# A change to a kernel

A Trainium2 kernel in raw Bass. Each change is traced through the code before it is run; then its result is given, and at the end why.

## The inputs

From the reference program:

~~~python
D_MODEL = 1024
BATCH = 1
SEQ = 1024
DEPTH = 1
SB_HEADS = 8
SB_HEAD_DIM = D_MODEL // SB_HEADS
SB_WIDTH = SB_HEADS * SB_HEAD_DIM
SB_BLOCK = 128
HG_HEADS = 8
HG_KEY_DIM = 128
HG_VAL_DIM = D_MODEL // HG_HEADS
HG_KEY_WIDTH = HG_HEADS * HG_KEY_DIM
HG_VAL_WIDTH = HG_HEADS * HG_VAL_DIM
HG_CHUNK = 64
N_BRANCHES = 2
RMS_EPS = 1e-6
IN_WIDTHS = (SB_WIDTH, SB_WIDTH, SB_WIDTH, SB_WIDTH,
             HG_KEY_WIDTH, HG_KEY_WIDTH, HG_VAL_WIDTH, HG_VAL_WIDTH,
             N_BRANCHES * D_MODEL)
IN_WIDTH = sum(IN_WIDTHS)
kernel_name = "hybrid_stickbreak_hgrn2_gated"
_drawn_inputs = setup_inputs
def setup_inputs(seed: int = 0) -> dict:
    key = jax.random.key(seed)
    ks = jax.random.split(key, 11)
    f32 = jnp.float32
    x = jax.random.normal(ks[0], (BATCH, SEQ, D_MODEL), f32)
    norm_g = 1.0 + 0.02 * jax.random.normal(ks[1], (DEPTH, D_MODEL), f32)
    w_in = jax.random.normal(ks[2], (DEPTH, D_MODEL, IN_WIDTH), f32) * D_MODEL ** -0.5
    b_gate = 0.1 * jax.random.normal(ks[3], (DEPTH, N_BRANCHES * D_MODEL), f32)
    lb_logits = 0.5 * jax.random.normal(ks[4], (DEPTH + 1, HG_HEADS, HG_KEY_DIM), f32)
    hg_norm_g = 1.0 + 0.02 * jax.random.normal(ks[5], (DEPTH, HG_HEADS, HG_VAL_DIM), f32)
    w_sb_proj = jax.random.normal(ks[6], (DEPTH, SB_WIDTH, D_MODEL), f32) * SB_WIDTH ** -0.5
    w_hg_proj = jax.random.normal(ks[7], (DEPTH, HG_VAL_WIDTH, D_MODEL), f32) * HG_VAL_WIDTH ** -0.5
    w_out = jax.random.normal(ks[8], (DEPTH, D_MODEL, D_MODEL), f32) * D_MODEL ** -0.5
    final_norm_g = 1.0 + 0.02 * jax.random.normal(ks[9], (D_MODEL,), f32)
    return {"x": x, "norm_g": norm_g, "w_in": w_in, "b_gate": b_gate, "lb_logits": lb_logits,
            "hg_norm_g": hg_norm_g, "w_sb_proj": w_sb_proj, "w_hg_proj": w_hg_proj,
            "w_out": w_out, "final_norm_g": final_norm_g}
def setup_inputs(seed=0):
    import zlib
    import numpy as np
    out = dict(_drawn_inputs(seed))
    spreads = {}
    factors = {'norm_g': 4.786,
     'b_gate': 4.224,
     'lb_logits': 3.246,
     'hg_norm_g': 8.0,
     'final_norm_g': 2.849}
    for name, (base, spread) in spreads.items():
        noise = np.random.default_rng([zlib.crc32(name.encode()), seed]).standard_normal(out[name].shape)
        drawn = base * np.exp(spread * noise) if base else spread * noise
        out[name] = __import__('jax').numpy.asarray(drawn.astype(out[name].dtype))
    for name, factor in factors.items():
        out[name] = (out[name] * factor).astype(out[name].dtype)
    return out
~~~

## The kernel

This version passes the check below. Parts that the changes do not touch are left out, as marked.

~~~python
from contextlib import ExitStack
import concourse.bass as bass
from concourse import mybir
F32 = mybir.dt.float32
F32R = mybir.dt.float32r
I32 = mybir.dt.int32
ACT = mybir.ActivationFunctionType
ALU = mybir.AluOpType
P = 128
D = 1024
S = 1024
KT = D // P
NT = S // P
HEADS = 8
HALF = S // 2
# ... lines 16 to 40 left out
N_GATE_PANELS = 2 * D // P
N_GATE_PAIRS = N_GATE_PANELS // 2
N_PAIRS = N_HEAD_PAIRS + N_GATE_PAIRS
POINTS = 4 * PRODUCTS
PAIR_POINTS = 2 * PRODUCTS
QK_AT = {0: 0, 2: 1, 4: 2, 6: 3, 8: 4, 11: 5, 14: 6, 17: 7}
TURN_AT = {4: (0, 0), 6: (1, 0), 8: (2, 0), 10: (3, 0), 12: (4, 0), 13: (4, 1), 15: (5, 0), 16: (5, 1),
           18: (6, 0), 19: (6, 1), 21: (7, 0), 22: (7, 1)}
PV_AT = {6: 0, 8: 1, 10: 2, 12: 3, 14: 4, 17: 5, 20: 6, 23: 7}
FINISH_AT = {13: 0, 23: 1}
HIGH_AT = {19: 0, 22: 1, 25: 2}
V_AT, I_AT = 1, 5
HG_AT = {1: 0, 3: 1, 6: 3, 9: 4, 12: 5, 15: 6, 17: 7, 19: 8, 21: 9, 23: 11, 26: 12}
OSB_FETCHED = {(1, 3): (0,), (2, 3): (2, 3), (3, 1): (1,), (3, 5): (4,), (4, 3): (5,), (7, 3): (6, 7)}
OSB_TIMES_Z = {2: (0,), 3: (2, 3), 4: (1,), 5: (4,), 6: (5,), 7: (6, 7)}
OSB_GATED = {3: (0,), 4: (2, 3), 5: (1,), 6: (4,), 7: (5, 6, 7)}
OSB_ORDER = (0, 2, 3, 1, 4, 5, 6, 7)
OUT_PANEL0 = KT
N_HG_PAIRS = KT // 2
BRANCH_SUMS = (P5, P6, P7, P3)
# ... lines 61 to 67 stand in the diff
    return j if j < 4 else 4 + 2 * (j - 4) + part
TURNS = 12
def turned_first(j, part):
    return j >= 4 and part == 0
def score_banks(j):
    n_banks = 1 if j < 4 else 2
    return 4 + (j % 2 if j < 4 else 0), n_banks, (j + 1) * P // n_banks
def need(engine, semaphore, value):
    if isinstance(value, int) and value <= 0:
        return
    engine.wait_ge(semaphore, value)
def products_before(n, s):
    if isinstance(n, int) and n == 0:
        return PRODUCTS
    if isinstance(n, int) and n == 1:
        return {P2: PRODUCTS + 2, P3: PRODUCTS + 2, P4: 2 * PRODUCTS, P6: PRODUCTS}.get(s, 1)
    return PRODUCTS * n + s + 1
def build(nc, x, norm_g, w_in, b_gate, lb_logits, hg_norm_g, w_sb, w_hg, w_out, final_g, out):
    ctx = ExitStack()
    with ctx:
        def sem(name):
            return ctx.enter_context(nc.semaphore(name))
        KB = 1024
# ... lines 91 to 95 left out
        a_hi = [place(f"a_hi{s}", s * OPERAND, [QUAD, HALF], F32R) for s in range(PRODUCTS)]
        a_lo = [place(f"a_lo{s}", s * OPERAND + 8 * KB, [QUAD, HALF], F32R) for s in range(PRODUCTS)]
        raw_a11 = place("raw_a11", P7 * OPERAND, [QUAD, HALF])
        raw_s3 = place("raw_s3", P7 * OPERAND + 8 * KB, [QUAD, HALF])
        raw_a21 = place("raw_a21", P5 * OPERAND, [QUAD, HALF])
        raw_s1 = place("raw_s1", P5 * OPERAND + 8 * KB, [QUAD, HALF])
        raw_s2 = place("raw_s2", P6 * OPERAND + 8 * KB, [QUAD, HALF])
        a21_hi = place("a21_hi", P3 * OPERAND, [QUAD, HALF], F32R)
        a21_lo = place("a21_lo", P3 * OPERAND + 8 * KB, [QUAD, HALF], F32R)
        W = PRODUCTS * OPERAND
# ... lines 106 to 120 left out
        u2 = place("u2", block_at(0), [HALF])
        u3 = place("u3", block_at(0) + 2 * KB, [HALF])
# ... lines 123 to 144 left out
        pair_hi = place("pair_hi", block_at(11), [HALF], F32R)
        pair_raw = place("pair_raw", block_at(11) + 2 * KB, [HALF])
        pair_lo = place("pair_lo", block_at(11) + 2 * KB, [HALF], F32R)
# ... lines 148 to 158 left out
        left_ss = place("left_ss", at + 192, [NT])
        rstd = place("rstd", at + 224, [NT])
# ... lines 161 to 163 left out
        x_tok = place("x_tok", block_at(3), [NT, D])
        small_rows = place("small_rows", block_at(11) + 512, [P])
        first_b = {rows_panel: [place(f"first_b{i}_{part}", block_at(at_block) + j * 2 * KB, [QUAD, P], F32R) for j, part in enumerate(("hi", "lo"))]
                   for i, (rows_panel, at_block) in enumerate((((0, 0), 0), ((1, 0), 15), ((1, 1), 12)))}
        raw_a12 = place("raw_a12", block_at(13), [QUAD, HALF])
        raw_s4 = raw_a12
        first_out = place("first_out", block_at(1), [4, HALF])
        square_dump = place("square_dump", block_at(16), [D])
        gate_out = [place("gate_out0", block_at(1), [S]), place("gate_out1", block_at(2), [S])]
        def own_tile(e, part):
            return block_at(5 + 2 * e + part) if e < 6 else (2 * (e - 6) + part) * BLOCK
# ... lines 175 to 181 left out
        gate_in = place("gate_in", block_at(0), [2, HALF])
        gate_next = place("gate_next", 108 * KB, [2, HALF])
        og_first = place("og_first", block_at(1), [2, QUAD, HALF])
        og_second = place("og_second", 16 * KB, [2, QUAD, HALF])
# ... lines 186 to 189 left out
        og_hi = {s: place(f"og_hi{s}", hi, [QUAD, HALF], F32R) for s, (hi, lo) in og_at.items()}
        og_lo = {s: place(f"og_lo{s}", lo, [QUAD, HALF], F32R) for s, (hi, lo) in og_at.items()}
        og_raw = {s: place(f"og_raw{s}", og_at[s][1], [QUAD, HALF]) for s in (P6, P7, P5, P3)}
        og_raw.update({P1: og_first[:, 0, :, :], P2: og_second[:, 0, :, :], P4: og_second[:, 1, :, :]})
        og_a21 = og_first[:, 1, :, :]
        hg_u2 = place("hg_u2", 8 * KB, [HALF])
        hg_u3 = place("hg_u3", 10 * KB, [HALF])
        def y_tile(e, part):
            return own_tile(e, part) if e < KT - 1 else 64 * KB + part * BLOCK
# ... lines 199 to 205 left out
        x_again = [place(f"x_again{i}", block_at(1 + i) if i < 4 else (i * 4) * KB, [D]) for i in range(NT)]
        hg_raw = [w_raw, place("hg_raw1", block_at(15), [2, KT, P]), w_raw, place("hg_raw3", 0, [2, KT, P])]
        res = [place(f"res{i}", W + (8 + 4 * i) * KB if i < NT - 1 else 104 * KB, [D]) for i in range(NT)]
        fg = place("fg", 108 * KB, [D])
        last_dump = place("last_dump", block_at(0), [HALF])
# ... lines 211 to 216 left out
        banks = ctx.enter_context(nc.psum_tensor("banks", [P, 8, HALF], F32))
# ... lines 218 to 316 left out
        panel_ready = sem("panel_ready")
        panel_done = sem("panel_done")
        gate_loaded = [sem("gate_loaded0"), sem("gate_loaded1")]
        next_loaded = [sem("next_loaded0"), sem("next_loaded1")]
        hg_ahead = sem("hg_ahead")
        gated = sem("gated")
        y_stored = [sem("y_stored0"), sem("y_stored1")]
        y_back = [sem(f"y_back{e}") for e in range(KT)]
        block_gated = sem("block_gated")
        y_made = sem("y_made")
        y_hi_ready = sem("y_hi_ready")
        y_ready = sem("y_ready")
        x_again_in = sem("x_again_in")
        fg_in = sem("fg_in")
        out_done = sem("out_done")
        res_ready = sem("res_ready")
        res_ss = sem("res_ss")
        left_done = sem("left_done")
        left_mean = sem("left_mean")
# ... lines 336 to 341 stand in the diff
            return t[:, b * HALF:(b + 1) * HALF]
        def quarter(t, i):
            return t[:, i * S // 4:(i + 1) * S // 4]
        def flat(t):
            return t[:, :, :].rearrange("p k n -> p (k n)")
        def part_of(b, s):
            return b[:, s, :, :].rearrange("p k e -> p (k e)")
        def raw_block(rows, panel, raw=w_raw):
            return raw[:, panel, rows * QUAD:(rows + 1) * QUAD, :].rearrange("p k e -> p (k e)")
        def gate_raw(g):
            return (w_raw, w_loaded, 32 * (N_HEAD_PAIRS + g // 2)) if g % 2 == 0 else (w_other, other_loaded, 32 * (g // 2 + 1))
        def by_rows(w):
            return w.rearrange("(k p) e -> p k e", p=P)
        def osb_loads(e):
            return osb_in[e], 32
        def ohg_loads(i):
            return ohg_in[i % 2], 32 * (i // 2 + 1)
        def ohg_tile(e):
            return (og_first if e < QUAD else og_second)[:, :, e % QUAD, :]
# ... lines 361 to 388 left out
        def second_weights(rows, panel):
            s = {(0, 0): P2, (1, 0): P3, (0, 1): P4}.get((rows, panel))
            return first_b[0, 0] if s is None else (b_hi[:, s, :, :], b_lo[:, s, :, :])
# ... lines 392 to 394 left out
        def out_bank(g):
            return banks[:, OUT_BANKS[g % 8], :]
# ... lines 397 to 401 left out
        def _(sp):
# ... lines 403 to 413 left out
            def load_head_pair(h, pair):
                load_pair(4 * h + pair, [group * D + h * P for group in HEAD_PAIRS[pair]])
            def load_gate_pair(g):
# ... lines 417 to 423 left out
                for i in range(2):
                    column = GATES * D + (2 * g + i) * P
# ... lines 426 to 432 left out
            def store_z(h, pair, dst):
                sp.wait_ge(block_taken, 5 * (4 * h + pair) + 4)
                sp.dma_start(dst[h], z_out[:, :]).then_inc(z_stored, 16)
# ... lines 436 to 447 left out
            def load_panel(t, source, first):
# ... lines 449 to 454 left out
                sp.dma_start(w_raw[:, t % 2, :, :],
                             by_rows(source)[:, :, bass.ds(first, P)]).then_inc(panel_loaded[t % 2], 16)
# ... lines 457 to 460 left out
            for i in range(2):
                sp.dma_start(w_raw[:, i, :, :], by_rows(w_in[0])[:, :, HEAD_PAIRS[0][i] * D:HEAD_PAIRS[0][i] * D + P]).then_inc(first_panel[i], 16)
# ... lines 463 to 501 left out
            def load_hg_pair(n):
# ... lines 503 to 507 left out
                for c in range(2):
                    first = (2 * i + c) * P
                    sp.dma_start(hg_raw[i][:, c, :, :], by_rows(w_hg[0])[:, :, first:first + P]).then_inc(hg_in[i], 16)
# ... lines 511 to 543 left out
                    load_y(4)
                    load_y(5)
                if i == 2:
                    load_panel(out_panel(0), w_out[0], 0)
                    load_panel(out_panel(1), w_out[0], P)
                if i == 3:
                    sp.wait_ge(raw_sum, 4 * (N_PAIRS + 4))
                    load_y(6)
                    load_y(7)
                    load_panel(out_panel(2), w_out[0], 2 * P)
                    load_panel(out_panel(3), w_out[0], 3 * P)
                for j in range(4 * i + 2, min(4 * i + 6, 4 * N_HG_PAIRS)):
                    load_gate(j)
            sp.wait_ge(product_done, PRODUCTS * (N_PAIRS + N_HG_PAIRS))
            for i in range(NT):
                sp.dma_start(x_again[i][:, :], x[0, i * P:(i + 1) * P, :]).then_inc(x_again_in, 16)
            sp.dma_start(fg[:, :], final_g.rearrange("(a n) -> a n", a=1).broadcast_to([P, D])).then_inc(fg_in, 16)
            for e in range(4, KT):
                load_panel(out_panel(e), w_out[0], e * P)
# ... lines 563 to 569 stand in the diff
            pool.wait_ge(const_made, 1)
            nc.gpsimd.affine_select(out=ident[:, :], in_=ident[:, :], compare_op=ALU.not_equal, fill=1.0,
                                    base=0, pattern=[[-1, P]], channel_multiplier=1).then_inc(const_made, 1)
            nc.gpsimd.memset(mean_w[:, :].bitcast(F32), 1.0 / P).then_inc(const_made, 1)
            nc.gpsimd.memset(level_mask[:, :, :], 1.0).then_inc(const_made, 1)
            nc.gpsimd.memset(spared[:, :], 0.0).then_inc(const_made, 1)
            pool.wait_ge(const_made, SPARED_MADE - 1)
            nc.gpsimd.affine_select(out=spared[:, :], in_=spared[:, :], compare_op=ALU.is_gt, fill=1.0,
                                    base=0, pattern=[[-1, P]], channel_multiplier=1).then_inc(const_made, 1)
            made = SPARED_MADE
            for level in range(MASKED):
                size = 1 << level
                pairs = P // 2 // size
                if size == 2:
                    view = level_mask[:, level, :].rearrange("p (b i) -> p b i", b=size)
                    nc.gpsimd.affine_select(out=view, in_=view, compare_op=ALU.is_ge, fill=0.0, base=0,
                                            pattern=[[-1, size], [-2 * size, pairs]], channel_multiplier=1).then_inc(const_made, 1)
                    made += 1
                    pool.wait_ge(const_made, made)
# ... lines 589 to 601 left out
            def tt(dst, a, b, op):
                return nc.gpsimd.tensor_tensor(dst, a, b, op)
# ... lines 604 to 621 left out
            for i, (rows, panel) in enumerate(FIRST_BLOCKS):
# ... lines 623 to 626 left out
            for k in range(QUAD):
                pool.wait_ge(a_ready, k + 1)
                pool.wait_ge(xn_ready, QUAD + k + 1)
                tt(raw_a11[:, k, :], a_hi[P1][:, k, :].bitcast(F32), a_lo[P1][:, k, :].bitcast(F32), ALU.add).then_inc(a_back, 1)
# ... lines 631 to 636 left out
            for i, (rows, panel) in enumerate(FIRST_BLOCKS[:3]):
                second_low(rows, panel, i + 1)
            pool.wait_ge(a_ready, KT)
            tt(flat(raw_a12), flat(a_hi[P2]).bitcast(F32), flat(a_lo[P2]).bitcast(F32), ALU.add).then_inc(a_back, 1)
            pool.wait_ge(first_rows_done, 1)
            second_low(*FIRST_BLOCKS[3], 4)
            def prepare(n, raw=w_raw, loaded=w_loaded, count=None):
                pool.wait_ge(loaded, 32 * n if count is None else count)
# ... lines 645 to 706 left out
        def _(act):
            def copy(dst, src):
                return nc.scalar.activation(dst, src, ACT.Copy)
            act.wait_ge(const_made, IDENT_MADE)
            nc.scalar.activation(square_dump[:, 0:P], ident[:, :], ACT.Sqrt).then_inc(ss_done, 1)
            def norm_tiles(first, n):
                for i in range(first, first + n):
                    act.wait_ge(x_in[i], 16)
                    act.wait_ge(ss_done, i + 1)
                    nc.scalar.activation(square_dump[:, :], x_tok[:, i, :], ACT.Square,
                                         accum_out=rstd[:, i:i + 1]).then_inc(ss_done, 1)
                    act.wait_ge(ss_done, i + 2)
                    nc.scalar.activation(rstd[:, i:i + 1], rstd[:, i:i + 1], ACT.Sqrt, scale=1.0 / D, bias=EPS).then_inc(rms_x, 1)
# ... lines 720 to 734 left out
            def split(n, s, raw=w_raw, loaded=w_loaded, count=None):
                if made_by(s):
                    act.wait_ge(raw_sum, 4 * n + made_by(s))
                else:
                    act.wait_ge(loaded, 32 * n if count is None else count)
                act.wait_ge(product_done, products_before(n - 1, s))
                copy(part_of(b_hi, s), raw_operand(s, raw)).then_inc(hi_ready, 1)
            def first_high(k):
                act.wait_ge(xT_done, k + 1)
                nc.scalar.activation(a_hi[P1 if k < QUAD else P2][:, k % QUAD, :], xT_bank(k), ACT.Copy,
                                     scale=ng[:, k:k + 1]).then_inc(a_hi_ready, 1)
            def second_high(k):
                act.wait_ge(xT_done, KT + k + 1)
                hi = a21_hi if k < QUAD else a_hi[P4]
                nc.scalar.activation(hi[:, k % QUAD, :], xT_bank(KT + k), ACT.Copy, scale=ng[:, k:k + 1]).then_inc(a2_hi_ready, 1)
# ... lines 750 to 777 left out
            def second_tile(k):
                act.wait_ge(xT_done, KT + k + 1)
                nc.scalar.activation(raw_a21[:, k, :], xT_bank(KT + k), ACT.Copy, scale=ng[:, k:k + 1]).then_inc(a_raw_ready, 1)
# ... lines 781 to 817 left out
            def take_c11(n, dst):
                copy(halfs(dst, 0), pair_bank(n, P1)).then_inc(first_taken, 1)
# ... lines 820 to 840 left out
            def take_tokens(dst, done):
                for g, bank in enumerate((attended, turned)):
                    act.wait_ge(tok_done, done + (g + 1))
                    copy(dst[:, 4 * g:4 * g + 4, :].rearrange("p t e -> p (t e)"), bank).then_inc(tok_ready, 1)
            def take_turned(h, j, part):
                g = turn_group(j, part)
                first = 4 * part
                n = min(4, j + 1 - first)
                act.wait_ge(wtr_done, 12 * h + g + 1)
                need(act, pv_done, 8 * h + j)
                nc.scalar.activation(wT[:, first:first + n, :].rearrange("p t e -> p (t e)"), turned[:, 0:n * P],
                                     ACT.Identity, scale=-1.0, bias=1.0).then_inc(wT_ready, 1)
            def sigmoids(h, j):
# ... lines 854 to 857 left out
                bank, n_banks, m = score_banks(j)
                score = banks[:, bank:bank + n_banks, 0:m]
                def keys(t):
                    return t[:, S - n:S].rearrange("p (c m) -> p c m", c=n_banks)
                nc.scalar.activation(keys(kappa[j % 2]), score, ACT.Sigmoid, scale=-SB_SCALE).then_inc(sig_done, 1)
# ... lines 863 to 865 left out
            def attend_hg(a, u):
                if u in (6, 7):
# ... lines 868 to 871 left out
                    for first in range(0, P, 2 * size):
                        last = copy(chunks[first:first + size, :, first + size:first + 2 * size],
                                    half[first:first + size, :, first // 2:first // 2 + size])
                    last.then_inc(hs_copied, 1)
                if u == 8:
                    act.wait_ge(ktr_done, a + 1)
                    act.wait_ge(decayed, 8 * a + 8)
                    for cols in (slice(0, HALF), slice(HALF, S - P)):
                        copy(forget[:, cols], hb[:, cols]).then_inc(kt_ready, 1)
                if u == 11:
                    act.wait_ge(ho_done, a + 1)
                    for b in range(2):
                        nc.scalar.activation(halfs(scT, b), halfs(hb, b), ACT.Square).then_inc(sq_done, 1)
                        nc.scalar.activation(halfs(sq_hi, b), halfs(hb, b), ACT.Square).then_inc(sq_hi_ready, 1)
                if u == 12:
                    act.wait_ge(hn_done, a + 1)
                    for b in range(2):
                        nc.scalar.activation(halfs(scT, b), (turned, attended)[b], ACT.Sqrt, bias=EPS).then_inc(rms_done, 1)
            def high_part(h, i):
                hi, raw, made = ((qk_hi, scT, 1), (pair_hi, pair_raw, 2), (quad_hi, quad_raw, 4))[i]
                act.wait_ge(product_made, 4 * h + made)
                nc.scalar.activation(hi[:, :], raw[:, :], ACT.Copy, scale=float(P)).then_inc(part_hi, 1)
            def first_half(h, attend):
                a = h - 1
                for u in range(POINTS):
# ... lines 897 to 899 left out
                    if u == 9:
                        act.wait_ge(product_done, PRODUCTS * n + P2 + 1)
                        need(act, sb_stored, 16 * h)
                        take_c11(pair, q_raw)
                    if u == PAIR_POINTS + 9:
                        act.wait_ge(product_done, PRODUCTS * n + P2 + 1)
                        need(act, tok_done, 4 * h)
# ... lines 907 to 916 left out
            def second_half(h):
                for u in range(POINTS):
# ... lines 919 to 923 left out
                    if u == 9:
                        act.wait_ge(product_done, PRODUCTS * n + P2 + 1)
                        need(act, hg_stored, 16 * h)
# ... lines 927 to 940 left out
                    if u == 13:
# ... lines 942 to 944 left out
                        nc.scalar.activation(forget[:, :], forget[:, :], ACT.Identity, scale=one_m_lb[:, bass.ds(h, 1)],
                                             bias=lb[:, bass.ds(h, 1)]).then_inc(forget_ready, 1)
                        act.wait_ge(forget_ready, h + 1)
                        nc.scalar.activation(hk[:, :], forget[:, :], ACT.Identity, scale=-1.0, bias=1.0).then_inc(hk_ready, 1)
                    if u == 15:
                        act.wait_ge(block_taken, 5 * (4 * h + 2) + 5)
                        act.wait_ge(first_taken, 4 * h + 3)
                        need(act, hg_norm, h)
# ... lines 953 to 959 left out
            def make_gate(g, i, cols, src):
                return nc.scalar.activation(gate_out[i][:, cols], src, ACT.Sigmoid, bias=bg[:, 2 * g + i:2 * g + i + 1])
            def finish_gate(g):
                act.wait_ge(block_taken, 5 * (N_HEAD_PAIRS + g) + 5)
                make_gate(g, 0, slice(HALF, S), gate_out[0][:, HALF:S]).then_inc(gate_made[0], 1)
# ... lines 965 to 977 left out
            def ohg_sigmoid(i):
                act.wait_ge(*ohg_loads(i))
                need(act, ohg_step, 2 * (i - 2) + 2)
# ... lines 981 to 1007 left out
            for g in range(N_GATE_PAIRS):
# ... lines 1009 to 1011 left out
                for p in range(PAIR_POINTS):
# ... lines 1013 to 1020 left out
                    if p == 9:
# ... lines 1022 to 1026 left out
                        make_gate(g, 0, slice(0, HALF), pair_bank(n, P1)).then_inc(first_taken, 1)
                    if p == 12:
                        act.wait_ge(block_taken, 5 * n + 4)
                        make_gate(g, 1, slice(0, S), gate_out[1][:, :]).then_inc(gate_made[1], 1)
# ... lines 1031 to 1064 left out
            for t in range(KT):
                need(act, panel_done, 2 * t)
# ... lines 1067 to 1106 left out
                    if i > 0 and p == 2:
                        y_high(4 * i - 1)
                    following = {6: P1, 7: P7, 9: P6, 10: P5, 11: P2, 12: P3}
                    if p in following and not last_pair:
                        hg_split(n + 1, following[p])
                    if last_pair and p in (4, 5, 9, 11):
                        e = (4, 5, 9, 11).index(p)
                        act.wait_ge(product_done, PRODUCTS * n + (P6 if e < 2 else P7) + 1)
                        split_panel(out_panel(e), out_weights(e)[0])
                    if p in (10, 12, 13):
                        y_high(4 * i + (10, 12, 13).index(p))
            y_high(4 * N_HG_PAIRS - 1)
            act.wait_ge(product_done, PRODUCTS * (N_PAIRS + N_HG_PAIRS))
            for e in range(4, KT):
                split_panel(out_panel(e), out_weights(e)[0])
            for i in range(NT):
                act.wait_ge(res_ready, i + 1)
                need(act, left_done, i)
# ... lines 1125 to 1136 stand in the diff
            def tt(dst, a, b, op):
                return v.tensor_tensor(dst, a, b, op)
            def scale_x(first, n):
                for i in range(first, first + n):
                    dve.wait_ge(rms_x, i + 1)
                    v.reciprocal(rstd[:, i:i + 1], rstd[:, i:i + 1]).then_inc(rstd_ready, 1)
                    dve.wait_ge(rstd_ready, i + 1)
                    v.tensor_scalar(x_tok[:, i, :], x_tok[:, i, :], rstd[:, i:i + 1], None, ALU.mult).then_inc(xn_ready, 1)
            def low_part(s, k, g, made):
                dve.wait_ge(a_hi_ready, made)
                v.scalar_tensor_tensor(out=a_lo[s][:, k % QUAD, :], in0=xT_bank(g), scalar=ng[:, k:k + 1],
                                       in1=a_hi[s][:, k % QUAD, :].bitcast(F32), op0=ALU.mult, op1=ALU.subtract).then_inc(a_ready, 1)
            def second_low(k):
                dve.wait_ge(a2_hi_ready, k + 1)
                hi, lo = (a21_hi, a21_lo) if k < QUAD else (a_hi[P4], a_lo[P4])
                v.scalar_tensor_tensor(out=lo[:, k % QUAD, :], in0=xT_bank(KT + k), scalar=ng[:, k:k + 1],
                                       in1=hi[:, k % QUAD, :].bitcast(F32), op0=ALU.mult, op1=ALU.subtract).then_inc(a2_ready, 1)
            def from_bank(dst, k, other, op):
                return v.scalar_tensor_tensor(out=dst[:, k % QUAD, :], in0=xT_bank(KT + k), scalar=ng[:, k:k + 1],
                                              in1=other[:, k % QUAD, :], op0=ALU.mult, op1=op)
# ... lines 1157 to 1182 left out
            for k in range(QUAD, KT):
                dve.wait_ge(s3_made, k - QUAD + 1)
                from_bank(raw_s2, k, raw_s3, ALU.add).then_inc(s2_made, 1)
            for k in range(QUAD, KT):
                dve.wait_ge(a_raw_ready, k - QUAD + 1)
                from_bank(raw_s1, k, raw_a21, ALU.add).then_inc(s1_made, 1)
# ... lines 1189 to 1199 left out
            def take(n, taken, products, dst, bank, other):
# ... lines 1201 to 1203 left out
                tt(dst, bank, other, ALU.add).then_inc(block_taken, 1)
# ... lines 1205 to 1209 left out
            def take_c22(pair, n, h=None):
                second = {QK_PAIR: k_raw, VZ_PAIR: z_out, QF_PAIR: forget, IZ_PAIR: z_out}
                if pair < GATE_PAIR:
                    dst = second[pair]
                else:
                    dst = gate_out[1]
                if pair == VZ_PAIR:
                    need(dve, z_stored, 32 * h)
                if pair == IZ_PAIR:
                    dve.wait_ge(z_stored, 32 * h + 16)
                take(n, 2, P5 + 1, halfs(dst, 1), pair_bank(pair if pair < GATE_PAIR else n, P5), u3[:, :])
            def take_c12(pair, n):
                dst = (k_raw, z_out, forget, z_out, gate_out[1])[pair]
                take(n, 3, P3 + 1, halfs(dst, 0), pair_bank(pair if pair < GATE_PAIR else n, P3), u2[:, :])
            def take_c21(pair, n, h=None):
                dst = (q_raw, turn_in, hq, turn_in, gate_out[0])[pair]
                if pair == QK_PAIR:
                    need(dve, sb_stored, 16 * h)
                if pair == VZ_PAIR:
                    need(dve, tok_done, 4 * h)
                if pair == QF_PAIR:
                    need(dve, hg_stored, 16 * h)
                if pair == IZ_PAIR:
                    dve.wait_ge(pv_done, 8 * h + 8)
                take(n, 4, P4 + 1, halfs(dst, 1), pair_bank(pair if pair < GATE_PAIR else n, P4), u2[:, :])
# ... lines 1235 to 1240 left out
            def weigh(h, j):
# ... lines 1242 to 1244 left out
                last = v.tensor_tensor_scan(own, own, spared[:, ::-1], 1.0, ALU.mult, ALU.max)
                if j:
# ... lines 1247 to 1249 left out
                    last = v.tensor_tensor_scan(others, others, others, kappa[j % 2][:, S - P:S - P + 1], ALU.mult, ALU.min)
# ... lines 1251 to 1259 left out
            def grow(m):
# ... lines 1261 to 1266 left out
                tt(q_odd, q_odd, even.broadcast_to([P, pairs, size]), ALU.mult).then_inc(grown, 1)
                tt(k_even, k_even, odd.broadcast_to([P, pairs, size]), ALU.mult).then_inc(grown, 1)
                return even, odd
            def multiply_totals(a, m, even, odd):
                dve.wait_ge(grown, 14 * a + 2 * m)
                total = chunk_total[:, :].unsqueeze(2) if m == LEVELS else even
                tt(total, even, odd, ALU.mult).then_inc(decayed, 1)
            def product(out_, q, k):
                tt(out_, q, k, ALU.mult).then_inc(product_made, 1)
            def low_products(h, i):
                hi, lo, raw = ((qk_hi, qk_lo, scT), (pair_hi, pair_lo, pair_raw), (quad_hi, quad_lo, quad_raw))[i]
                dve.wait_ge(part_hi, 3 * h + i + 1)
                v.scalar_tensor_tensor(out=lo[:, :], in0=raw[:, :], scalar=float(P), in1=hi[:, :].bitcast(F32),
                                       op0=ALU.mult, op1=ALU.subtract).then_inc(sums_ready, 1)
            def make_hq(h):
                dve.wait_ge(hq_sig, h + 1)
                tt(hq[:, :], hq[:, :], scT[:, :], ALU.mult).then_inc(hq_ready, 1)
            def prepare_scores(h):
# ... lines 1285 to 1287 left out
                tt(hq[:, :], hq[:, :], forget[:, :], ALU.mult).then_inc(decayed, 1)
# ... lines 1289 to 1301 left out
            def take_quads(a, b, bank, taken):
                dst = halfs(scT, b).rearrange("p (n i f) -> p n i f", n=NT // 2, f=4)[:, :, :, 2:4]
                src = bank.rearrange("p (key n i query) -> p key n i query", key=2, n=NT // 2, query=2)
                for key in range(2):
                    dve.wait_ge(const_made, CONSTANTS)
                    dve.wait_ge(hs_taken, TAKEN * a + (taken + key))
                    v.copy_predicated(dst, level_mask[:, 1, :].bitcast(I32).rearrange("p (key i) -> p key i", key=2)[:, key, :]
                                      .unsqueeze(1).unsqueeze(3).broadcast_to([P, NT // 2, P // 4, 2]),
                                      src[:, key]).then_inc(hs_taken, 1)
            def take_scores(a):
                for n in range(1, 5):
                    dve.wait_ge(hs_done, TAKEN * a + n)
                tt(scT[:, :].rearrange("p (n t) -> p n t", n=NT), hb.rearrange("p (n t) -> p n t", n=NT),
                   ident[:, :].unsqueeze(1).broadcast_to([P, NT, P]), ALU.mult).then_inc(hs_taken, 1)
# ... lines 1316 to 1327 left out
            def take_level(a, u, between=None):
# ... lines 1329 to 1332 left out
                if between is not None:
# ... lines 1334 to 1336 left out
                if size < 32:
                    dve.wait_ge(const_made, CONSTANTS)
                    dve.wait_ge(hs_taken, TAKEN * a + TAKEN_AT.get(u - 1, 6))
                    for first in range(0, P, 32):
                        rows = slice(first, first + 32)
                        last = v.copy_predicated(chunks[rows, :, rows].rearrange("p n (i two b) -> p n i two b", two=2, b=size)[:, :, :, 1, :],
                                                 level_mask[rows, u - 1, first // 2:first // 2 + 16].bitcast(I32).rearrange("p (i b) -> p i b", b=size)
# ... lines 1344 to 1347 left out
            def carry_states(a):
                dve.wait_ge(kv_done, a + 1)
                dve.wait_ge(decayed, 8 * a + 8)
                for n in range(NT - 1):
# ... lines 1352 to 1354 left out
                    else:
                        dve.wait_ge(state_step, 7 * a + n)
                        v.scalar_tensor_tensor(out=new, in0=hk[:, (n - 1) * P:n * P], scalar=chunk_total[:, n:n + 1],
                                               in1=kv, op0=ALU.mult, op1=ALU.add).then_inc(state_step, 1)
            def take_output(a):
# ... lines 1360 to 1362 left out
                for b in range(2):
                    v.tensor_scalar(halfs(hq, b), halfs(hb, b), hgn[:, bass.ds(a, 1)], None, ALU.mult).then_inc(on_done, 1)
# ... lines 1365 to 1367 left out
            def normalize(a):
                dve.wait_ge(recip_done, 4 * a + 4)
                dve.wait_ge(on_done, 2 * a + 2)
                tt(hq[:, :], hq[:, :], scT[:, :], ALU.mult).then_inc(hg_norm, 1)
            def first_half(h, n, pairs, attend):
                a = h - 1
                qk = pairs[0] == QK_PAIR
                parts = [(pair if pair < GATE_PAIR else i) for i, pair in enumerate(pairs)]
# ... lines 1376 to 1447 left out
            v.tensor_scalar(one_m_lb[:, :], lb[:, :], -1.0, 1.0, ALU.mult, ALU.add).then_inc(lb_step, 1)
# ... lines 1449 to 1455 left out
            def osb_multiply(e):
                dve.wait_ge(*osb_loads(e))
                tt(osb_raw[e][:, :], osb_raw[e][:, :], osb_z[e][:, :], ALU.mult).then_inc(osb_times_z, 1)
            def osb_gate(e):
                dve.wait_ge(osb_sig_done, OSB_ORDER.index(e) + 1)
                tt(osb_raw[e][:, :], osb_raw[e][:, :], osb_z[e][:, :], ALU.mult).then_inc(osb_gated, 1)
# ... lines 1462 to 1464 left out
            def gate_ohg(i):
                raw = ohg_tile(OHG_ORDER[i])
                dve.wait_ge(*ohg_loads(i))
                tt(raw, raw, both(z_in[i % 2]), ALU.mult).then_inc(ohg_step, 1)
                dve.wait_ge(ohg_step, 2 * i + 1)
                dve.wait_ge(ohg_sig_done, i + 1)
                tt(raw, raw, both(og_sig[i % 2]), ALU.mult).then_inc(ohg_step, 1)
            def branch_sums(s):
                dve.wait_ge(ohg_step, 2 * KT)
                if s == P5:
                    a, b, op = og_a21, og_raw[P4], ALU.add
# ... lines 1476 to 1544 left out
            def gate_sb(t, b):
# ... lines 1546 to 1548 left out
                need(dve, y_stored[b], 16 * t)
                tt(halfs(ysb_out, b), pj[b], into[:, b, :], ALU.mult).then_inc(gated, 1)
# ... lines 1551 to 1564 left out
            def y_part(i, product, other):
# ... lines 1566 to 1568 left out
                bank = y_bank(j)
                dve.wait_ge(product_done, PRODUCTS * n + product + 1)
                if other is None:
                    dve.wait_ge(gate_loaded[i % 2], 16 * (HG_GATES + i // 2 + 1))
                    tt(bank, pair_bank(n, product), gate_in[:, i % 2, :], ALU.mult).then_inc(first_taken, 1)
                    dve.wait_ge(first_taken, n + 1)
                else:
                    taken = 5 * n + {0: 2, 2: 3, 3: 4}[j]
                    dve.wait_ge(block_taken, taken)
                    tt(bank, pair_bank(n, product), other[:, :], ALU.add).then_inc(block_taken, 1)
                    dve.wait_ge(block_taken, taken + 1)
                    dve.wait_ge(gate_loaded[i % 2], 16 * (HG_GATES + i // 2 + 1))
                    tt(bank, bank, gate_in[:, i % 2, :], ALU.mult).then_inc(block_gated, 1)
                    dve.wait_ge(block_gated, 3 * (i // 4) + {0: 1, 2: 2, 3: 3}[j])
                dve.wait_ge(y_back[e], 16)
                tt(bank, bank, halfs(y_in[e], half), ALU.add).then_inc(y_made, 1)
# ... lines 1585 to 1588 left out
            for i in range(N_HG_PAIRS):
                n = N_PAIRS + i
                dve.wait_ge(p1_copied, n + 1)
                take(n, 0, P6 + 1, hg_u2[:, :], pair_bank(n, P6), hg_u3[:, :])
                if i == 0:
                    branch_low(P4)
                else:
                    y_low(4 * i - 1)
                take(n, 1, P7 + 1, hg_u3[:, :], pair_bank(n, P7), hg_u2[:, :])
                y_part(4 * i, P5, hg_u3)
                y_part(4 * i + 1, P2, None)
                y_low(4 * i)
                y_part(4 * i + 2, P3, hg_u2)
                y_low(4 * i + 1)
                y_part(4 * i + 3, P4, hg_u2)
                y_low(4 * i + 2)
            y_low(4 * N_HG_PAIRS - 1)
            dve.wait_ge(x_again_in, 16 * NT)
            def last_norm(i):
# ... lines 1608 to 1622 stand in the diff
                if g >= NT:
                    last_norm(i)
        @block.tensor
        def _(pe):
            mm = nc.tensor.matmul
            pe.wait_ge(const_made, IDENT_MADE)
            for i in range(24):
                nc.tensor.transpose(banks[:, KT - 1, i % 4 * P:(i % 4 + 1) * P], ident[:, :], ident[:, :])
            def turn_x(tile, k):
                return nc.tensor.transpose(xT_bank(KT * (tile // 4) + k)[:, tile % 4 * P:(tile % 4 + 1) * P],
                                           x_tok[:, tile, k * P:(k + 1) * P], ident[:, :])
            def multiply(bank, s, ks, opens):
                for k in ks:
                    for z, (w, t) in enumerate(((b_hi, a_hi), (b_hi, a_lo), (b_lo, a_hi))):
                        last = mm(bank, w[:, s, k, :], t[s][:, k, :], start=opens and k == 0 and z == 0,
                                  stop=k == QUAD - 1 and z == 2, skip_group_check=not opens)
                return last
            def product_waits(n, s):
                if s == P1:
                    pe.wait_ge(w_ready, PRODUCTS * n + 1)
                if s == P6:
                    pe.wait_ge(w_ready, PRODUCTS * n + SPLITS_BEFORE[P6])
                    need(pe, first_taken, n)
                if s == P7:
                    pe.wait_ge(w_ready, PRODUCTS * n + SPLITS_BEFORE[P7])
                    need(pe, block_taken, 5 * (n - 1) + 4)
# ... lines 1649 to 1670 left out
            def turn_tokens(src):
                for bank, first in ((attended, 0), (turned, 4)):
                    for i in range(4):
                        last = nc.tensor.transpose(tile(bank, i), tile(src, first + i), ident[:, :])
                    last.then_inc(tok_done, 1)
            def scores(h, j):
                if j == 0:
                    pe.wait_ge(qk_split, 2 * h + 2)
                    need(pe, on_done, 2 * h)
                elif j > 1:
                    pe.wait_ge(sig_done, 8 * h + (j - 1 if j < 4 else j))
                bank, n_banks, m = score_banks(j)
                for c in range(n_banks):
                    for z, (q, k) in enumerate(((q_hi, k_hi), (q_hi, k_lo), (q_lo, k_hi))):
                        last = mm(banks[:, bank + c, 0:m], tile(q, j), k[:, c * m:(c + 1) * m], start=z == 0, stop=z == 2)
                last.then_inc(qk_done, 1)
            def turn(h, j, part):
                g = turn_group(j, part)
# ... lines 1689 to 1691 left out
                need(pe, wT_ready, TURNS * h + g)
                n = (j + 1) * P
                for i in range(4 * part, min(4 * part + 4, j + 1)):
# ... lines 1695 to 1705 left out
            def attend_hg(a, u):
                def sum_up(bank, hi, lo):
                    mm(bank, mean_w[:, :], hi, start=True, stop=False)
                    return mm(bank, mean_w[:, :], lo, start=False, stop=True)
# ... lines 1710 to 1723 left out
                if 3 <= u <= LEVELS:
# ... lines 1725 to 1728 left out
                    for n in range(NT):
                        if size >= 32:
                            for first in range(0, P, 2 * size):
                                keys = slice(n * P + first, n * P + first + size)
                                queries = slice(keys.stop, keys.stop + size)
                                column = n * 64 + first // 2
                                last = mm(half[first:first + size, column:column + size], hk[:, keys], hq[:, queries],
                                          start=True, stop=True)
                        else:
                            for first in range(0, P, 32):
                                odd = tile(hq, n)[:, first:first + 32].rearrange("p (i two b) -> p i two b", two=2, b=size)[:, :, 1, :]
                                last = mm(half[first:first + 32, n * 16:(n + 1) * 16].rearrange("p (i b) -> p i b", b=size),
                                          tile(hk, n)[:, first:first + 32], odd, start=True, stop=True)
# ... lines 1742 to 1762 left out
                if u == 12:
                    pe.wait_ge(sq_split, 2 * a + 2)
                    for b, bank in enumerate((turned, attended)):
                        mm(bank, mean_w[:, :], halfs(sq_hi, b), start=True, stop=False)
                        last = mm(bank, mean_w[:, :], halfs(sq_lo, b), start=False, stop=True)
# ... lines 1768 to 1773 left out
            def turn_values(h):
                pe.wait_ge(v_made, 2 * h + 2)
                need(pe, rms_done, 2 * h)
# ... lines 1777 to 1813 left out
            def first_block(tokens, panel, k, weights=first_weights, bank=None):
                bank = banks[:, panel if bank is None else bank, :]
# ... lines 1816 to 1820 left out
                for z, (w, t) in enumerate(((hi, h_hi), (hi, h_lo), (lo, h_hi))):
                    last = mm(bank, w[:, k % QUAD, :], t[:, k % QUAD, :], start=k == 0 and z == 0, stop=k == KT - 1 and z == 2,
# ... lines 1823 to 1862 left out
            for i, ((tokens, panel), bank) in enumerate(SECOND_BLOCKS.items()):
# ... lines 1864 to 1869 left out
                for k in range(KT):
                    last = first_block(tokens, panel, k, second_weights, bank)
# ... lines 1872 to 1884 left out
            def branch_tile(b, c, k):
                for z, (w, o) in enumerate(((w_hi, osb_hi), (w_hi, osb_lo), (w_lo, osb_hi))):
# ... lines 1887 to 1900 left out
                pe.wait_ge(osb_split, max(OSB_ORDER.index(i) for i in range(k + 1)) + 1)
                for b in range(2):
                    last = branch_tile(b, 0, k)
                    if k == KT - 1:
                        last.then_inc(panel_done, 1)
            branch_panel(1, 1)
            for t in range(2, KT):
                branch_panel(t, t % 2)
            for i in range(N_HG_PAIRS):
                n = N_PAIRS + i
                for s in range(PRODUCTS):
                    product_waits(n, s)
                    if i == 0:
                        pe.wait_ge(branch_ready, s + 1)
                        if s in (P1, P6):
                            pe.wait_ge(gated, 2 * KT - 1 + s)
                    for k in range(QUAD):
                        for z, (w, t) in enumerate(((hg_b_hi, og_hi), (hg_b_hi, og_lo), (hg_b_lo, og_hi))):
# ... lines 1919 to 1928 stand in the diff
                    for z, (y, w) in enumerate(((y_hi, hi), (y_lo, hi), (y_hi, lo))):
                        last = mm(dst, tile(y[k], i), w[:, first:first + n, k, :], start=k == 0 and z == 0, stop=k == KT - 1 and z == 2)
                return last
            pe.wait_ge(block_taken, 5 * (N_PAIRS + N_HG_PAIRS - 1) + 1)
            pe.wait_ge(first_taken, N_PAIRS + N_HG_PAIRS)
            pe.wait_ge(panel_ready, OUT_PANEL0 + 2)
            for g in range(2):
                out_group(g, 0, 2, g == 0)
            pe.wait_ge(panel_ready, OUT_PANEL0 + 4)
            for g in range(2):
                out_group(g, 2, 2).then_inc(out_done, 1)
            for g in range(2, 2 * NT):
                if g == NT // 2:
                    pe.wait_ge(y_ready, 2 * KT)
# ... lines 1943 to 1949 stand in the diff
    import concourse.bacc as bacc
    from concourse.bass_utils import run_bass_kernel_spmd
    nc = bacc.Bacc("TRN2", target_bir_lowering=False, num_devices=1, dynamic_dma_scratch_size=1024)
    arrays = {f"in_{name}": np.ascontiguousarray(inputs[name]) for name in _INS}
    args = [nc.dram_tensor(name, a.shape, mybir.dt.from_np(a.dtype), kind="ExternalInput").ap() for name, a in arrays.items()]
    out = nc.dram_tensor("out", (1, S, D), F32, kind="ExternalOutput").ap()
    build(nc, *args, out)
    r = run_bass_kernel_spmd(nc, [arrays], core_ids=[0])
    return r.results[0]["out"]
~~~

## The check

Each version is built for the chip and then run in the instruction-level simulator with its race detector on. The run must end, and the outputs must be finite and agree with the reference within bounds. A version can fail by a data race, a semaphore race, a deadlock, NaN or inf, wrong values, a read of memory that it has not written, or a refusal by the build. The simulator fills memory that was never written with NaN and refuses most reads of bytes that still belong to an earlier tile.

## Change 1, to the kernel above

~~~diff
--- before.py
+++ after.py
@@ -61,7 +61,8 @@
 OHG_ORDER = (4, 5, 6, 7, 0, 1, 2, 3)
 Y_BLOCKS = ((1, 1), (0, 0), (1, 0), (0, 1))
 OUT_BANKS = (0, 1, 4, 5, 2, 6, 3, 7)
-NORM_PIECES = [(i, slice(0, D)) for i in range(NT - 1)] + [(NT - 1, slice(0, HALF)), (NT - 1, slice(HALF, D))]
+NORM_PIECES = [(i, slice(0, D)) for i in range(NT - 1)] + [(NT - 1, slice(0, HALF))]
+LAST_PARTS = (slice(HALF, HALF + HALF // 2), slice(HALF + HALF // 2, D))
 def out_panel(e):
     return OUT_PANEL0 + e
 def turn_group(j, part):
@@ -336,6 +337,9 @@
         res_rms = sem("res_rms")
         res_rstd = sem("res_rstd")
         normed = sem("normed")
+        last_mean = sem("last_mean")
+        last_half = sem("last_half")
+        gained = sem("gained")
         stored = sem("stored")
         block = ctx.enter_context(nc.Block())
         def halfs(t, b):
@@ -563,7 +567,7 @@
             for done, (i, cols) in enumerate(NORM_PIECES):
                 sp.wait_ge(normed, done + 1)
                 sp.dma_start(out[0, i * P:(i + 1) * P, cols], res[i][:, cols]).then_inc(stored, 16)
-            sp.wait_ge(stored, 16 * len(NORM_PIECES))
+            sp.wait_ge(stored, 16 * len(NORM_PIECES) + 16)
         @block.gpsimd
         def _(pool):
             nc.gpsimd.memset(ident[:, :], 0.0).then_inc(const_made, 1)
@@ -1125,12 +1129,28 @@
                 nc.scalar.activation(last_dump[:, :], res[i][:, 0:HALF], ACT.Square, accum_out=left_ss[:, i:i + 1]).then_inc(left_done, 1)
             act.wait_ge(left_done, NT)
             act.wait_ge(left_mean, 1)
-            for i in range(NT):
+            for i in range(NT - 1):
                 act.wait_ge(res_ready, NT + i + 1)
                 need(act, res_ss, i)
                 nc.scalar.activation(last_dump[:, :], res[i][:, HALF:D], ACT.Square, accum_out=rstd[:, i:i + 1]).then_inc(res_ss, 1)
                 act.wait_ge(res_ss, i + 1)
                 nc.scalar.activation(rstd[:, i:i + 1], rstd[:, i:i + 1], ACT.Sqrt, scale=1.0 / D, bias=left_ss[:, i:i + 1]).then_inc(res_rms, 1)
+            i = NT - 1
+            for part, cols in enumerate(LAST_PARTS):
+                act.wait_ge(res_ready, NT + i + 1 + part)
+                act.wait_ge(res_ss, i + part)
+                if part == 1:
+                    act.wait_ge(last_mean, 1)
+                nc.scalar.activation(last_dump[:, 0:HALF // 2], res[i][:, cols], ACT.Square, accum_out=rstd[:, i:i + 1]).then_inc(res_ss, 1)
+                act.wait_ge(res_ss, i + 1 + part)
+                if part == 0:
+                    nc.scalar.activation(left_ss[:, i:i + 1], rstd[:, i:i + 1], ACT.Identity, scale=1.0 / D, bias=left_ss[:, i:i + 1]).then_inc(last_mean, 1)
+            nc.scalar.activation(rstd[:, i:i + 1], rstd[:, i:i + 1], ACT.Sqrt, scale=1.0 / D, bias=left_ss[:, i:i + 1]).then_inc(res_rms, 1)
+            act.wait_ge(res_rstd, NT)
+            act.wait_ge(gained, 3)
+            nc.scalar.activation(res[i][:, HALF:D], x_again[i][:, HALF:D], ACT.Copy, scale=rstd[:, i:i + 1]).then_inc(last_half, 1)
+            act.wait_ge(last_half, 1)
+            act.dma_start(out[0, i * P:(i + 1) * P, HALF:D], res[i][:, HALF:D]).then_inc(stored, 16)
         @block.vector
         def _(dve):
             v = nc.vector
@@ -1608,15 +1628,30 @@
                 dve.wait_ge(res_rms, i + 1)
                 v.reciprocal(rstd[:, i:i + 1], rstd[:, i:i + 1]).then_inc(res_rstd, 1)
                 dve.wait_ge(res_rstd, i + 1)
+                if i == NT - 1:
+                    dve.wait_ge(gained, 1)
+                    v.tensor_scalar(res[i][:, 0:HALF], x_again[i][:, 0:HALF], rstd[:, i:i + 1], None, ALU.mult).then_inc(normed, 1)
+                    return
                 for cols in (cols for tile, cols in NORM_PIECES if tile == i):
                     v.scalar_tensor_tensor(out=res[i][:, cols], in0=res[i][:, cols], scalar=rstd[:, i:i + 1], in1=fg[:, cols],
                                            op0=ALU.mult, op1=ALU.mult).then_inc(normed, 1)
             dve.wait_ge(fg_in, 16)
             for g in range(2 * NT):
                 c, i = g // NT, g % NT
+                if g == 2 * NT - 1:
+                    for part, cols in enumerate(LAST_PARTS):
+                        dve.wait_ge(out_done, g + 1 + part)
+                        tt(res[i][:, cols], out_bank(g - 7 * part)[:, part * HALF // 2:(part + 1) * HALF // 2], x_again[i][:, cols], ALU.add).then_inc(res_ready, 1)
+                        dve.wait_ge(res_ready, g + 1 + part)
+                        tt(x_again[i][:, cols], res[i][:, cols], fg[:, cols], ALU.mult).then_inc(gained, 1)
+                    last_norm(i)
+                    break
                 dve.wait_ge(out_done, g + 1)
                 cols = slice(c * HALF, (c + 1) * HALF)
                 tt(res[i][:, cols], out_bank(g), x_again[i][:, cols], ALU.add).then_inc(res_ready, 1)
+                if g == NT - 1:
+                    dve.wait_ge(res_ready, g + 1)
+                    tt(x_again[i][:, cols], res[i][:, cols], fg[:, cols], ALU.mult).then_inc(gained, 1)
                 if g == NT:
                     dve.wait_ge(left_done, NT)
                     v.tensor_scalar(left_ss[:, :], left_ss[:, :], 1.0 / D, EPS, ALU.mult, ALU.add).then_inc(left_mean, 1)
@@ -1919,10 +1954,10 @@
                             last = mm(pair_bank(n, s), w[s][:, k, :], t[s][:, k, :], start=s <= P5 and k == 0 and z == 0,
                                       stop=k == QUAD - 1 and z == 2, skip_group_check=s > P5)
                     last.then_inc(product_done, 1)
-            def out_group(g, first, n, by_tile=False):
+            def out_group(g, first, n, by_tile=False, bank=None):
                 c, i = g // NT, g % NT
                 hi, lo = (o_hi, o_lo) if c == 0 else (wo_hi, wo_lo)
-                dst = out_bank(g)[:, first * P:(first + n) * P].rearrange("p (g e) -> p g e", g=n)
+                dst = (out_bank(g) if bank is None else bank)[:, first * P:(first + n) * P].rearrange("p (g e) -> p g e", g=n)
                 for k in range(KT):
                     if by_tile and k >= KT - 2:
                         pe.wait_ge(y_ready, 2 * KT - 2 + (k - (KT - 2)))
@@ -1943,7 +1978,12 @@
                 if g == NT:
                     pe.wait_ge(panel_ready, OUT_PANEL0 + KT)
                 need(pe, res_ready, g - 7)
-                out_group(g, 0, 4).then_inc(out_done, 1)
+                if g == 2 * NT - 1:
+                    for part in range(2):
+                        need(pe, res_ready, g - 7 + part)
+                        out_group(g, 2 * part, 2, bank=out_bank(g - 7 * part)).then_inc(out_done, 1)
+                else:
+                    out_group(g, 0, 4).then_inc(out_done, 1)
 _INS = ("x", "norm_g", "w_in", "b_gate", "lb_logits", "hg_norm_g", "w_sb_proj", "w_hg_proj", "w_out", "final_norm_g")
 def kernel(**inputs):
     import numpy as np
~~~

### Trace

1. Hunks in order.
   - `NORM_PIECES` loses its ninth entry, and `LAST_PARTS` = (512:768, 768:1024) appears.
   - New semaphores are `last_mean`, `last_half` and `gained`.
   - The final SP wait on `stored` becomes `16 * len(NORM_PIECES) + 16`.
   - ACT: the second-half loop stops at tile 6. Tile 7 runs in two parts over `res[7]`, `last_dump`, `rstd` column 7 and `left_ss` column 7, then a scaled Copy and a DMA from the ACT queue.
   - DVE: `last_norm(7)` becomes one `tensor_scalar`. Group 15 splits in two. `x_again[7]` is overwritten by `res * fg`, and a lower-half product is added at g = 7.
   - PE: `out_group` takes a bank, and group 15 is issued as two halves into two banks.

2. PE, group 15. `OUT_BANKS = (0, 1, 4, 5, 2, 6, 3, 7)`, so `out_bank(15)` is bank 7 and `out_bank(15 - 7)` = `out_bank(8)` is bank 0. Part 0 has first = 0, n = 2 and writes bank 7 columns 0:256. Part 1 has first = 2 and writes bank 0 columns 256:512. The weights are `w[:, 2:4, k, :]`, the same form that the two-panel calls use for g = 0 and 1. DVE reads `out_bank(g - 7 * part)[:, part * HALF // 2:(part + 1) * HALF // 2]`, which is bank 7 0:256 and bank 0 256:512. The places agree, and `LAST_PARTS` gives `res` columns 512:768 and 768:1024 for panels 4+0..1 and 4+2..3.

3. Is bank 0 free when part 1 opens it? Its last user is group 8, read by the DVE add that makes `res_ready` 9. PE waits `need(pe, res_ready, g - 7 + part)` = 9. Bank 7's last user is group 7, whose add makes `res_ready` 8, and the wait is 8. The PSUM page says `start` clears the written bits of the whole bank. Here the halves sit in different banks, and each group starts at k = 0, z = 0. While DVE reads bank 7 for part 0, PE writes bank 0, so there is no same-bank meeting.

4. `out_done` counts. Groups 0 and 1 give 2, groups 2..14 bring 15, and the parts bring 16 and 17. DVE waits `g + 1 + part` = 16 and 17. All increments come from PE matmuls, which the Trainium skill (TensorE page) says complete in program order.

5. `res_ready` counts. g = 0..14 give 15, then 16 and 17. ACT waits `NT + i + 1 + part`: tile 0 waits 9, tile 6 waits 15, tile 7 waits 16 and 17. PE at g = 15 needs only 8 and 9, both long before. No value is met by a wrong increment, since DVE alone increments.

6. DVE at g = 7. The add writes `res[7][:, 0:512]` and gives `res_ready` 8. `dve.wait_ge(res_ready, g + 1)` = 8 precedes the product, so the read after write on one engine is fenced. The product overwrites `x_again[7][:, 0:512]`, whose one reader was that add. `fg` was awaited by `dve.wait_ge(fg_in, 16)` before the loop, and `x_again` by `16 * NT`. `gained` becomes 1. ACT reads `res[7][:, 0:HALF]` for its square meanwhile, read against read. All operands of the product are SBUF fp32 at partition 0.

7. DVE at g = 15. Part 0: add to columns 512:768, `res_ready` 16, wait 16, product into `x_again[7]` 512:768, `gained` 2. Part 1 likewise gives 17 and 3 on 768:1024. Does part 1 touch part 0's columns? No, the slices are disjoint. Then `last_norm(7)` and `break`, so the old path through `last_norm` below is not run twice.

8. ACT, tile 7, part 0. After tiles 0..6 `res_ss` is 7 and `act.wait_ge(res_ss, i + part)` = 7 covers the previous write of `last_dump`. Square sums into `rstd[:, 7:8]`, `res_ss` 8, wait 8. Identity then writes `left_ss[:, 7:8]` = rstd/D + left_ss, with the same column as bias and output. Can the bias be overwritten before it is used? One element per partition is involved, computed from its own bias, so the read precedes the write. The DVE write of all `left_ss` columns is ordered by `act.wait_ge(left_mean, 1)`, and tiles 0..6 read other columns.

9. Part 1. The waits are `res_ready` 17, `res_ss` 8 and `last_mean` 1. The second Square overwrites `rstd` column 7. Its reader, the Identity, is finished by `last_mean`. If the accumulator added to old contents the sum would be wrong, yet the value starts anew: the earlier tiles reuse `rstd` columns that hold old norms in the same way, and the ScalarE tables page has the accumulator adding only the instruction's results along the free dimension. `res_ss` 9, wait `i + 1 + part` = 9. Sqrt gives sqrt(ss2/D + (ssLeft/D + EPS) + ss1/D), the full mean square. `res_rms` becomes 8.

10. `last_norm(7)`: wait `res_rms` 8, reciprocal, `res_rstd` 8, wait 8. Then `gained` 1 and `res[7][:, 0:512]` = `x_again` × rstd. Who may still read that half of `res`? The ACT left square is done by `left_done` NT, awaited by DVE at g = 8, and the DVE product of step 6 by `gained` 1. `normed` becomes 7 + 1 = 8, and SP's eight pieces wait 1..8; the eighth stores columns 0:HALF only.

11. ACT tail. `res_rstd` 8 and `gained` 3 are awaited; then Copy with a per-partition `scale` writes `res[7][:, 512:1024]`, the form that `first_high` already uses with `ng`. Earlier readers of that half are the two Squares (`res_ss` 9) and the two DVE products (`gained` 3). The written columns are disjoint from SP's store and from DVE's write. The old factor fg is already in `x_again`, so the value is res·fg·rstd. The DMA follows `last_half` 1.

12. `stored`: SP's eight DMAs and ACT's one add 9 × 16 = 144, from two queues. Could a mixture meet the wait early? `16 * 8 + 16` = 144 needs every increment, and it is the only wait printed on it. The DMA page allows a DMA from ACT as HWDGE.

13. Cycle check at the end: PE parts need `res_ready` 8 and 9; DVE needs `out_done` 16 and 17; ACT needs 16 and 17 of `res_ready`; DVE's `last_norm` needs `res_rms` 8; ACT's Copy needs `res_rstd` 8 and `gained` 3, both before or inside DVE's straight line. Nothing waits backwards.

14. Other uses. `x_again[7]` lies at 28 KiB and `res[7]` at 104 KiB, `fg` at 108 KiB; none moves. Three semaphores are added; the total stands partly in left-out lines. `return` and `break` skip no increment that is awaited.

15. Weighing: no printed line fails. The riskiest new access is PE reopening bank 0 for part 1 of group 15, closed by `need(pe, res_ready, g - 7 + part)` with value 9. Next is ACT's overwrite of the upper half of `res[7]`, closed by `act.wait_ge(gained, 3)`. The remaining doubt is the two-queue `stored` semaphore and the semaphore total. The forecast is a pass.

Verdict before the run: it passes the check (chance of passing: 90 in 100).

### Result

The version passed the check. It also gave the right result on a Trainium2 chip.

## Why change 1 passed

A near version failed with a data race:

~~~text
PsumBankConflict: PSUM bank conflict (core 0): PE WRITE(banks) and the earlier DVE READ(banks) both use PSUM bank 0, partitions 0-31, and nothing orders them: the earlier instruction is DVE instruction #1051 and engine PE is only synchronized with DVE instructions through #1049.
Prior Instruction I-3868 : DVE TensorTensor wait:S[out_done]>=9 out=[dt.float32@res0_248_set+512:[[1024, 128], [1, 512]]] in=[dt.float32@banks_set:[[4096, 128], [1, 512]], dt.float32@x_again0_238_set+512:[[1024, 128], [1, 512]]] op=AluOpType.add  update:S[res_ready]++1
[cut]
~~~

From that version to this one:

~~~diff
--- before.py
+++ after.py
@@ -1981,4 +1981,5 @@
                 if g == 2 * NT - 1:
                     for part in range(2):
+                        need(pe, res_ready, g - 7 + part)
                         out_group(g, 2 * part, 2, bank=out_bank(g - 7 * part)).then_inc(out_done, 1)
                 else:
~~~

The change splits group 15 over two banks: `out_group(g, 2 * part, 2, bank=out_bank(g - 7 * part))` writes `out_bank(15)` = bank 7, then `out_bank(8)` = bank 0. The wait ahead of the branch, `need(pe, res_ready, g - 7)`, has value 8. That covers group 7, the last user of bank 7, but not group 8, whose add in bank 0 makes `res_ready` 9. The line in the loop, `need(pe, res_ready, g - 7 + part)`, waits 8 and then 9, so part 1 opens bank 0 only after that read.

The near version lacked this line. Its message names a PE write against the DVE read of bank 0. The reader is `DVE TensorTensor wait:S[out_done]>=9` writing `res0` at offset 512, which is the add of g = 8, tile 0, DVE instruction #1051. PE was synchronized only through #1049: a wait of 8 reaches the add of g = 7 but not the later one.

The bank rule comes from the message and from the PSUM page, which forbids two engines on one bank and quadrant at once. In the kernel before the change group 15 used bank 7 alone, so the wait of 8 sufficed.

The trace in hindsight. The forecast was right. Step 3 decided it: it found group 8 as the last user of bank 0, the add that makes `res_ready` 9, and the added wait of value 9. The near run confirms that pair. Recounting `out_done` (2, then 15, then 16 and 17), `res_ready` (17 at the end), `res_ss` (9), `normed` (8) and `stored` (144) agrees with the code. The pass settles the doubts of steps 12 and 14, the two-queue `stored` wait and the semaphore total, the latter resting on left-out lines. The chip's right result is reported separately.

To carry over. When one matmul group is split over a second, reused PSUM bank, recount the wait for each bank from the last reader of that bank; a wait sized for the first bank need not cover the second.
